# A change to a kernel

A Trainium2 kernel in raw Bass. Each change is traced through the code before it is run; then its result is given, and at the end why.

## The inputs

From the reference program:

~~~python
D_MODEL = 1024
BATCH = 1
SEQ = 512
DEPTH = 2
DEC_BATCH = 1
DEC_SEQ = 64
PAST_LEN = 256
CHUNK = 64
N_A = DEPTH // 2
N_B = DEPTH - N_A
POOL_WINDOWS = (2, 4, 8, 16)
POOL_GROUPS = len(POOL_WINDOWS)
POOL_WIDTH = D_MODEL // 2
POOL_GROUP_DIM = POOL_WIDTH // POOL_GROUPS
POOL_HIST = max(POOL_WINDOWS) - 1
FOX_HEAD_DIM = 64
FOX_WIDTH = D_MODEL // 2
FOX_HEADS = FOX_WIDTH // FOX_HEAD_DIM
MEM_TOKENS = 256
MEM_HEADS = 4
MEM_WIDTH = D_MODEL // 2
MEM_HEAD_DIM = MEM_WIDTH // MEM_HEADS
MIX_WIDTH = POOL_WIDTH + MEM_WIDTH
D_FF = ((8 * D_MODEL // 3 + 255) // 256) * 256
Q_BLOCK = 128
EPS = 1e-6
FORGET_BIAS_INIT = 3.0
FOX_SCALE = FOX_HEAD_DIM ** -0.5
MEM_SCALE = MEM_HEAD_DIM ** -0.5
kernel_name = 'yoco_pool_fox_stream_step'
_drawn_inputs = setup_inputs
def setup_inputs(seed: int = 0) -> dict:
    key = jax.random.key(seed)
    ks = iter(jax.random.split(key, 40))
    D = D_MODEL
    def nrm(shape, scale=1.0):
        return scale * jax.random.normal(next(ks), shape, jnp.float32)
    def gain(shape):
        return 1.0 + nrm(shape, 0.05)
    inp = {}
    inp['x_prompt'] = nrm((BATCH, SEQ, D))
    inp['x_sample'] = nrm((DEC_BATCH, DEC_SEQ, D))
    inp['state_pool'] = nrm((N_A, DEC_BATCH, POOL_HIST, POOL_WIDTH))
    inp['cache_fox_k'] = nrm((DEC_BATCH, PAST_LEN, FOX_HEADS, FOX_HEAD_DIM))
    inp['cache_fox_v'] = nrm((DEC_BATCH, PAST_LEN, FOX_HEADS, FOX_HEAD_DIM))
    inp['cache_fox_logf'] = jax.nn.log_sigmoid(FORGET_BIAS_INIT + nrm((DEC_BATCH, PAST_LEN, FOX_HEADS)))
    inp['cache_mem_k'] = nrm((DEPTH, DEC_BATCH, MEM_TOKENS, MEM_HEADS, MEM_HEAD_DIM))
    inp['cache_mem_v'] = nrm((DEPTH, DEC_BATCH, MEM_TOKENS, MEM_HEADS, MEM_HEAD_DIM))
    inp['mem_prompt'] = nrm((BATCH, MEM_TOKENS, D))
    inp['g_mix'] = gain((DEPTH, D))
    inp['w_in'] = nrm((DEPTH, D, MIX_WIDTH), D ** -0.5)
    inp['w_out'] = nrm((DEPTH, MIX_WIDTH, D), MIX_WIDTH ** -0.5)
    inp['q_norm_mem'] = gain((DEPTH, MEM_HEAD_DIM))
    inp['g_mem'] = gain((DEPTH, D))
    inp['w_mem_kv'] = nrm((DEPTH, D, 2 * MEM_WIDTH), D ** -0.5)
    inp['k_norm_mem'] = gain((DEPTH, MEM_HEAD_DIM))
    inp['w_pool'] = nrm((N_A, POOL_GROUPS, POOL_GROUP_DIM, POOL_GROUP_DIM), POOL_GROUP_DIM ** -0.5)
    inp['pool_scale'] = 1.0 + nrm((N_A, POOL_WIDTH), 0.1)
    inp['q_norm_fox'] = gain((N_B, FOX_HEAD_DIM))
    inp['g_kv'] = gain((D,))
    inp['w_kv'] = nrm((D, 2 * FOX_WIDTH + FOX_HEADS), D ** -0.5)
    inp['k_norm_fox'] = gain((FOX_HEAD_DIM,))
    inp['b_f'] = FORGET_BIAS_INIT + nrm((FOX_HEADS,), 0.1)
    inp['g_ffn'] = gain((DEPTH, D))
    inp['w_gu'] = nrm((DEPTH, D, 2 * D_FF), D ** -0.5)
    inp['w_down'] = nrm((DEPTH, D_FF, D), D_FF ** -0.5)
    return inp
def setup_inputs(seed=0):
    import zlib
    import numpy as np
    out = dict(_drawn_inputs(seed))
    spreads = {}
    factors = {'cache_fox_logf': 7.337, 'q_norm_mem': 8.0, 'q_norm_fox': 7.929}
    for name, (base, spread) in spreads.items():
        noise = np.random.default_rng([zlib.crc32(name.encode()), seed]).standard_normal(out[name].shape)
        drawn = base * np.exp(spread * noise) if base else spread * noise
        out[name] = __import__('jax').numpy.asarray(drawn.astype(out[name].dtype))
    for name, factor in factors.items():
        out[name] = (out[name] * factor).astype(out[name].dtype)
    return out
~~~

## The kernel

This version passes the check below. Parts that the changes do not touch are left out, as marked.

~~~python
from contextlib import ExitStack
import numpy as np
import concourse.bass as bass
from concourse import mybir
F32 = mybir.dt.float32
F32R = mybir.dt.float32r
BF16 = mybir.dt.bfloat16
ACT = mybir.ActivationFunctionType
ALU = mybir.AluOpType
AX = mybir.AxisListType
P = 128
EPS = 1e-6
# ... lines 13 to 16 left out
def at(base, per=0, i=0):
# ... lines 18 to 20 left out
class Step:
    def __init__(self, kind=None, p=None, g=None, view=None, ncol=None, moving=None, evac=None, c=None,
                 first=None, xs=None, layer=None, s=None, buf=None, width=None, m=None, n=None, gain=None,
# ... lines 24 to 26 left out
        self.kind = kind
# ... lines 28 to 30 left out
        self.ncol = ncol
# ... lines 32 to 34 left out
        self.first = first
        self.xs = xs
        self.layer = layer
        self.s = s
        self.buf = buf
        self.width = width
# ... lines 41 to 47 left out
        self.jobs = jobs
        self.ys = ys
        self.y = y
        self.mh = mh
        self.r = r
        self.which = which
# ... lines 54 to 57 left out
        self.rjob = rjob
        self.j = j
        self.att = att
# ... lines 61 to 63 left out
        self.per = per
        self.nq = nq
        self.nk = nk
        self.last = last
def encoder_kernel(nc, ins, outs):
    x_prompt, x_sample = ins["x_prompt"], ins["x_sample"]
    D = x_prompt.shape[2]
    L = x_prompt.shape[1]
    LS = x_sample.shape[1]
    T = L + LS
    KC = D // P
    DEPTH = ins["w_in"].shape[0]
    FF = ins["w_down"].shape[1]
    FC = FF // P
    MT_TOK = ins["mem_prompt"].shape[1]
    MK = MT_TOK // P
    HIST = ins["state_pool"].shape[2]
    PAST = ins["cache_fox_k"].shape[1]
    PK = PAST // P
    FH = ins["cache_fox_k"].shape[2]
    FD = ins["cache_fox_k"].shape[3]
    W2 = D // 2
    HC = W2 // P
    HALF = T // 2
    TT = L // P
    NT = TT + 1
    assert L % P == 0 and LS == 64 and DEPTH == 2 and HC == 4 and FD == 64 and FC % 2 == 0
    assert TT == 4 and MK == 2 and PK == 2 and HALF <= 512
    SUB = [(FC + 3 - s) // 4 for s in range(4)]
    SUB0 = [sum(SUB[:s]) for s in range(4)]
# ... lines 94 to 100 stand in the diff
    def take(what, n=1):
        count[what] += n
        if what == "job":
            for m in range(count["job"] - n, count["job"]):
                units_before[m] = count["unit"]
        return count[what] - n
    def add(kind, **f):
        s = Step(kind=kind, **f)
        steps.append(s)
        return s
    def panel(view, nk, ncol=P):
        p = take("panel")
        panel_shape.append((nk, ncol))
        return p
    def group(view, ncol, moving, evac, **f):
        p = panel(view, KC, ncol)
        g = take("acc")
        add("group", p=p, g=g, view=view, ncol=ncol, moving=moving, **f)
        add("evac", p=p, g=g, evac=evac, **f)
        return g
    def square(buf, c, g, width):
        return add("square", s=take("sq"), buf=buf, c=c, g=g, width=width).s
    def norm(s, buf, c, gain, width, block):
        n = add("norm", s=s, m=take("job"), n=take("normed"), buf=buf, c=c, gain=gain,
                width=width, block=block, layer=layer).n
        sq_of_norm[n] = s
        return n
    def turn(name, **f):
        return add("turn", name=name, m=take("job"), **f).m
    def store(name, **f):
        return add("store", name=name, o=take("store"), **f).o
    def resid(layer, which, nsub, pbase):
        f = dict(layer=layer, which=which, nsub=nsub, p=pbase, g=take("acc", KC), o=count["store"],
                 final=layer == DEPTH - 1 and which == "down", body=4 if nsub == 1 else 2)
        if f["final"]:
            f.update(m=take("job", KC))
        else:
            f.update(xs=take("xs", KC), s=take("sq", KC), z=take("zero"), rjob=rjob[0])
        add("resid", **f)
    rjob = [0]
    marks = {}
    def colsof(w, n0, n1):
        return lambda: w[:, :, n0:n1]
    w_in = [ins["w_in"][i].rearrange("(k p) n -> p k n", p=P) for i in range(DEPTH)]
    w_out = [ins["w_out"][i].rearrange("(k p) n -> p k n", p=P) for i in range(DEPTH)]
    w_mem = [ins["w_mem_kv"][i].rearrange("(k p) n -> p k n", p=P) for i in range(DEPTH)]
# ... lines 147 to 166 stand in the diff
        for n in range(len(rows) + 3):
            if n < len(rows):
# ... lines 169 to 296 stand in the diff
        if layer == 0:
            assert count["ys"] == KC
        resid(layer, "out", 1, p)
        p = count["panel"]
        for n in range(2 * FC):
            panel(None, KC)
        add("up", layer=layer, p=p, g=take("acc", 2 * FC), j=take("h", FC), xs=layer * 2 * KC + KC,
            m=take("job"), r=take("r"), s=count["sq"])
        rjob[0] = count["job"] - 1
        p = count["panel"]
        for n in range(KC):
            for s in range(4):
                panel(None, SUB[s])
        resid(layer, "down", 4, p)
        xsq_of[layer + 1] = count["sq"]
    NPANEL = count["panel"]
# ... lines 313 to 317 left out
    with ctx:
        def place(name, shape, dt, offset):
            return nc.alloc_sbuf_tensor_at(name, shape, dt, offset=offset)
        XB = KC * T * 4
        o_x = base
        o_xh = o_x + XB
        o_hh = o_xh + 2 * XB
        o_hl = o_hh + FC * T * 4
# ... lines 326 to 349 left out
        SQ = small("SQ", [P, 2, T], F32)
        ACC = small("ACC", [P, T], F32)
        TG = small("TG", [P, T], F32)
        TU = small("TU", [P, T], F32)
        TGU = [TG, TU]
        IDENT = small("IDENT", [P, P], F32)
        ONES = small("ONES", [P, P], F32)
        BLK = small("BLK", [P, P], F32)
        IDB = small("IDB", [P, P], BF16)
        MASK = small("MASK", [P, P], BF16)
        NVEC = 8 * 7 + 4 + HC + 2
        VROW = small("VROW", [NVEC, P], F32)
        VEC = small("VEC", [P, NVEC], F32)
# ... lines 363 to 370 left out
        G_MIX, G_FFN, G_KV, G_MEM = 0, 16, 32, 40
# ... lines 372 to 374 left out
        c0 = o_xh
        MB = KC * MT_TOK * 4
        MH = place("MH", [P, KC, MT_TOK], F32R, a0)
        ML = place("ML", [P, KC, MT_TOK], F32R, b0)
        MTR = place("MTR", [P, KC, MT_TOK], F32, a0 + MB)
        MRAW = place("MRAW", [P, MK, D], F32, b0 + MB)
        UW = HIST + L + HIST + LS
# ... lines 382 to 385 left out
        WP = place("WP", [P, HC, P], F32, o_l3)
        TRI = place("TRI", [P, L], F32, o_l3 + (NT + PK) * 96 * 4)
        assert o_l3 + (NT + PK) * 96 * 4 + L * 4 <= o_hl
        ZQ = place("ZQ", [P, HC, T], F32, b0 + 2 * MB)
# ... lines 390 to 392 left out
        SEL = place("SEL", [96, FH, P], BF16, o_cfv + PK * W2 * 4)
        assert o_cfv + PK * W2 * 4 + FH * P * 2 <= o_raw
        PR = place("PR", [P, 3, 512], F32, a0)
        FT = place("FT", [96, L + PAST + LS], F32, a0)
        PT = place("PT", [P, 2, 512], F32, b0)
        STG = [place("STG0", [P, NT, P], F32, b0 + MB + 4096), place("STG1", [P, NT, P], F32, b0 + 4096)]
        CMK = place("CMK", [P, MK, W2], F32, a0 + MB)
        CFK = place("CFK", [P, PK, W2], F32, a0 + MB + 4096)
        PST = place("PST", [HIST, 2, W2], F32, a0 + MB + 4096)
        CMV = place("CMV", [P, MK, W2], F32, b0 + MB)
        XR = place("XR", [P, TT, D], F32, o_hh)
        XRS = place("XRS", [LS, D], F32, o_hl)
        FK = place("FK", [P, HC, T], F32, c0)
        PW = place("PW", [P, 2, UW], F32, c0)
        o_vt = c0 + HC * T * 4
        VT = place("VT", [P, NT, W2], F32, o_vt)
        MKTOK = place("MKTOK", [P, MK, W2], F32, o_vt)
        PD = place("PD", [P, 2, T], F32, o_vt + 4096)
        o_c1 = o_vt + NT * W2 * 4
        CFKT = place("CFKT", [P, HC, PAST], F32, o_c1)
        MKT = place("MKT", [P, HC, MT_TOK], F32, o_c1 + 4096)
        MV = place("MV", [P, MK, W2], F32, o_c1 + 8192)
        CMKT = place("CMKT", [P, HC, MT_TOK], F32, o_c1 + 12288)
        YST = [place(f"YST{k}", [P, NT, P], F32, c0 + k * NT * P * 4) for k in range(2)]
        assert o_c1 + 16384 <= o_hh
        LG = small("LG", [P, 6, NT, FH], F32)
        ACCP = ctx.enter_context(nc.psum_tensor("ACCP", [P, 2, 2, 512], F32))
        MISC = ctx.enter_context(nc.psum_tensor("MISC", [P, 2, 2, 512], F32))
        def sem(name):
# ... lines 422 to 425 left out
        misc_done, misc_free = sem("misc_done"), sem("misc_free")
        sq_ready, sq_free = sem("sq_ready"), sem("sq_free")
        half_taken = sem("half_taken")
        xh_ready, xl_ready = sem("xh_ready"), sem("xl_ready")
        yh_ready, yl_ready = sem("yh_ready"), sem("yl_ready")
        mh_ready, ml_ready = sem("mh_ready"), sem("ml_ready")
        r_ready, rm_ready = sem("r_ready"), sem("rm_ready")
        ln_done = sem("ln_done")
        inv_ready, normed = sem("inv_ready"), sem("normed")
# ... lines 435 to 442 left out
        mem_stored, misc_stored = sem("mem_stored"), sem("misc_stored")
# ... lines 444 to 460 left out
        def r_scale(act, a, m, r):
            for k, (lo, hi) in enumerate(halves(T)):
                a.activation(R[:, lo:hi], MISC[:, m % 2, k, 0:hi - lo], ACT.Ln, bias=EPSC[:, 0:1], scale=1.0 / D)\
                    .then_inc(misc_free if k else ln_done, 1)
            act.wait_ge(misc_free, m + 1)
            a.activation(R[:], R[:], ACT.Exp, scale=-0.5).then_inc(r_ready, 1)
        def evac(s, dve, v):
            dve.wait_ge(panel_used, s.p + 1)
            ps = ACCP[:, s.g % 2]
            if s.evac in ("mk", "mv"):
                dve.wait_ge(rm_ready, s.layer + 1)
                dst = MKT[:, s.c] if s.evac == "mk" else TGU[s.c % 2][:, 0:MT_TOK]
                v.tensor_tensor(dst, ps[:, 0, 0:MT_TOK], RM[:], ALU.mult).then_inc(acc_free, 1)
# ... lines 474 to 481 left out
            if s.evac == "gate":
                for b, (lo, hi) in enumerate(halves(T)):
                    v.tensor_tensor(TG[0:FH, lo:hi], ps[0:FH, b, 0:hi - lo], R[0:FH, lo:hi], ALU.mult).then_inc(f_evac, 1)
                dve.wait_ge(f_evac, 2)
                dve.wait_ge(clf_loaded, 32)
                v.tensor_scalar(TG[0:FH], TG[0:FH], BF[:, 0:1], None, ALU.add).then_inc(acc_free, 1)
                return
            dst = {"q": ZQ[:, s.c], "fq": FQ[:, s.c], "fk": FK[:, s.c], "fv": TGU[s.c % 2][:]}[s.evac]
# ... lines 490 to 498 stand in the diff
            dve.wait_ge(consts_dve, DVE_CONSTS)
            sums = U[:, s.c]
            for n in range(s.c + 1):
                lo = 2 ** (n + 1) - 1
                if done:
                    dve.wait_ge(window_done, done)
                v.tensor_tensor(PW[:, n % 2, lo:UW], sums[:, lo:UW], sums[:, lo - 2 ** n:UW - 2 ** n], ALU.add).then_inc(window_done, 1)
                done += 1
                sums = PW[:, n % 2]
            if s.n >= 2:
                dve.wait_ge(pool_mm, s.n - 1)
            dve.wait_ge(window_done, done)
            d, u = PD[:, s.n % 2], U[:, s.c]
            q0, s0 = HIST, 2 * HIST + L
            v.scalar_tensor_tensor(d[:, w - 1:L], sums[:, q0 + w - 1:q0 + L], 1.0 / w, u[:, q0 + w - 1:q0 + L], ALU.mult, ALU.subtract).then_inc(window_done, 1)
            v.scalar_tensor_tensor(d[:, L:T], sums[:, s0:s0 + LS], 1.0 / w, u[:, s0:s0 + LS], ALU.mult, ALU.subtract).then_inc(window_done, 1)
# ... lines 515 to 525 stand in the diff
            dve.wait_ge(recip_ready, r.u + 1)
            pr = PR[0:r.nq, r.u % 3, 0:r.nk]
            v.tensor_scalar(pr, pr, STAT[0:r.nq, 2, r.u % 4:r.u % 4 + 1], None, ALU.mult).then_inc(probs_normed, 1)
        @block.sync
        def _(sp):
            def load(p, src, per=0, i=0):
                nk, ncol = panel_shape[p]
                src = src if not callable(src) else src()
                if p >= RAW_SLOTS:
                    sp.wait_ge(lo_ready, at(p - RAW_SLOTS + 1, per, i))
                sp.dma_start(RAW[:, p % RAW_SLOTS, 0:nk, 0:ncol], src).then_inc(raw_loaded[p % RAW_SLOTS], 16)
            for s in steps:
                if s.kind == "group":
                    load(s.p, s.view)
# ... lines 540 to 555 left out
        def _(gp):
# ... lines 557 to 632 left out
        def _(act):
# ... lines 634 to 648 left out
            def split_hi(q, per=0, i=0):
                if q >= NPANEL:
                    return
                nk, ncol = panel_shape[q]
# ... lines 653 to 660 left out
            for s in steps:
                if s.kind == "group":
                    split_hi(s.p + 2)
                elif s.kind == "turn":
# ... lines 665 to 687 left out
                    elif s.name in ("cmk", "cfk"):
                        dst = CMKT if s.name == "cmk" else CFKT
                        a.activation(dst[:], ps.rearrange("p b (k t) -> p (b k) t", t=2 * P), ACT.Copy).then_inc(misc_free, 1)
                    elif s.name == "state":
                        a.activation(PST[:], ps[0:HIST], ACT.Copy).then_inc(misc_free, 1)
                    elif s.name == "fk":
# ... lines 694 to 696 left out
                        a.activation(st[:, 0:TT], ps[:, 0].rearrange("p (t c) -> p t c", c=P), ACT.Copy).then_inc(ln_done, 1)
                        a.activation(st[0:LS, TT], ps[0:LS, 1, 0:P], ACT.Copy).then_inc(misc_free, 1)
                    elif s.name == "fv":
                        if s.c == 0:
                            act.wait_ge(mem_stored, 32 * DEPTH)
                        a.activation(VT[:, 0:TT, s.c * P:(s.c + 1) * P], ps[:, 0].rearrange("p (t c) -> p t c", c=P), ACT.Copy).then_inc(ln_done, 1)
                        a.activation(VT[0:LS, TT, s.c * P:(s.c + 1) * P], ps[0:LS, 1, 0:P], ACT.Copy).then_inc(misc_free, 1)
                    elif s.name == "gate":
                        act.wait_ge(consts_dve, DVE_CONSTS)
                        a.activation(LG[:, 1, 0:TT], ps[:, 0, 0:TT * FH].rearrange("p (t h) -> p t h", h=FH), ACT.Copy).then_inc(ln_done, 1)
                        a.activation(LG[0:LS, 1, TT], ps[0:LS, 0, TT * FH:NT * FH], ACT.Copy).then_inc(misc_free, 1)
                elif s.kind == "square":
                    if s.g is not None:
                        act.wait_ge(acc_free, s.g + 1)
                        src = BUF[s.buf][:, s.c]
                    else:
                        act.wait_ge(misc_free, NT + 1)
                        src = X[:, s.c]
                    if s.s >= 2:
                        act.wait_ge(sq_free, s.s - 1)
                    a.activation(SQ[:, s.s % 2, 0:s.width], src, ACT.Square).then_inc(sq_ready, 1)
                elif s.kind == "split_x0":
                    a.activation(XH[:, s.c], X[:, s.c], ACT.Copy, scale=VEC[:, G_MIX + s.c:G_MIX + s.c + 1]).then_inc(xh_ready, 1)
                elif s.kind == "split_kv":
# ... lines 721 to 733 stand in the diff
                        r_scale(act, a, s.m, s.r)
                    else:
                        a.activation(RM[:], MISC[:, s.m % 2, 0, 0:MT_TOK], ACT.Ln, bias=EPSC[:, 0:1], scale=1.0 / D).then_inc(misc_free, 1)
                        act.wait_ge(misc_free, s.m + 1)
                        a.activation(RM[:], RM[:], ACT.Exp, scale=-0.5).then_inc(rm_ready, 1)
                elif s.kind == "norm":
                    act.wait_ge(misc_done, s.m + 1)
                    n = FD if s.block else P
                    hv = halves(s.width)
                    for k, (lo, hi) in enumerate(hv):
                        a.activation(SQ[:, s.s % 2, lo:hi], MISC[:, s.m % 2, k, 0:hi - lo], ACT.Ln, bias=EPSC[:, 0:1], scale=1.0 / n)\
                            .then_inc(misc_free if k == len(hv) - 1 else ln_done, 1)
                    act.wait_ge(misc_free, s.m + 1)
                    a.activation(SQ[:, s.s % 2, 0:s.width], SQ[:, s.s % 2, 0:s.width], ACT.Exp, scale=-0.5).then_inc(inv_ready, 1)
                elif s.kind == "pool":
                    act.wait_ge(pool_mm, s.n + 1)
                    for k, (lo, hi) in enumerate(halves(T)):
                        a.activation(HH[:, s.c, lo:hi], ACCP[:, s.g % 2, k, 0:hi - lo], ACT.Copy, scale=VEC[:, PSC + s.c:PSC + s.c + 1])\
                            .then_inc(yh_ready if k else ln_done, 1)
                elif s.kind == "log_sigmoid":
                    act.wait_ge(gate_steps, 1)
                    a.activation(LG[:, 3], LG[:, 2], ACT.Exp, scale=-1.0).then_inc(gate_act, 1)
                    act.wait_ge(gate_steps, 2)
                    a.activation(LG[:, 5], LG[:, 4], ACT.Ln).then_inc(gate_act, 1)
                elif s.kind == "cumsum":
# ... lines 759 to 770 stand in the diff
                                 accum_out=STAT[0:r.nq, 1, r.u % 4:r.u % 4 + 1]).then_inc(probs_ready, 1)
                elif s.kind == "turn_probs":
                    r = s.r
                    act.wait_ge(probs_turned, r.u + 1)
                    if r.u >= 2:
                        act.wait_ge(pv_done, r.u - 1)
                    ps = MISC[:, 1, r.u % 2].rearrange("p (k q) -> p k q", q=P)
                    pt = PT[:, r.u % 2].rearrange("p (k q) -> p k q", q=P)
                    full = r.nk // P
                    rest = r.nk % P
                    a.activation(pt[:, 0:full, 0:r.nq], ps[:, 0:full, 0:r.nq], ACT.Copy).then_inc(ln_done if rest else pt_ready, 1)
                    if rest:
                        a.activation(pt[0:rest, full, 0:r.nq], ps[0:rest, full, 0:r.nq], ACT.Copy).then_inc(pt_ready, 1)
                elif s.kind == "values" and s.r.last:
# ... lines 785 to 787 left out
                    a.activation(HH[:, c, 0:L], ACCP[:, r.g % 2, 0, 0:L], ACT.Copy).then_inc(ln_done, 1)
                    a.activation(HH[:, c, L:T], ACCP[:, r.g % 2, 1, 0:LS], ACT.Copy).then_inc(yh_ready, 1)
                elif s.kind == "resid":
                    gain = (G_FFN + KC * s.layer) if s.which == "out" else (G_MIX + KC)
                    if s.which == "out":
                        act.wait_ge(mem_stored, 32 * (s.layer + 1))
# ... lines 794 to 858 left out
        def _(dve):
# ... lines 860 to 871 left out
            def split_lo(q, per=0, i=0):
                if q >= NPANEL:
                    return
                nk, ncol = panel_shape[q]
                dve.wait_ge(hi_ready, at(q + 1, per, i))
                v.tensor_tensor(WL[:, q % SPLIT_SLOTS, 0:nk, 0:ncol], RAW[:, q % RAW_SLOTS, 0:nk, 0:ncol],
                                WH[:, q % SPLIT_SLOTS, 0:nk, 0:ncol], ALU.subtract).then_inc(lo_ready, 1)
            def split_lo_x(dst, x, gain, hi):
                return v.scalar_tensor_tensor(dst, x, gain, hi, ALU.mult, ALU.subtract)
            def sum_squares(q, width, first, acc, per=0, i=0):
                dve.wait_ge(sq_ready, at(q + 1, per, i))
                if first:
                    return v.tensor_copy(acc, SQ[:, q % 2, 0:width]).then_inc(sq_free, 1)
                dve.wait_ge(sq_free, at(q, per, i))
                return v.tensor_tensor(acc, acc, SQ[:, q % 2, 0:width], ALU.add).then_inc(sq_free, 1)
            split_lo(0)
            split_lo(1)
            for s in steps:
                if s.kind == "group":
                    split_lo(s.p + 2)
                elif s.kind == "square" and s.g is None:
                    sum_squares(s.s, T, s.c == 0, ACC[:])
                elif s.kind == "split_x0":
                    dve.wait_ge(xh_ready, s.xs + 1)
                    split_lo_x(XL[:, s.c], X[:, s.c], VEC[:, G_MIX + s.c:G_MIX + s.c + 1], XH[:, s.c]).then_inc(xl_ready, 1)
                elif s.kind == "split_kv":
# ... lines 898 to 908 stand in the diff
                            "mk": VEC[:, KN_M + s.layer:KN_M + s.layer + 1], "fk": VEC[:, KN_F:KN_F + 1]}[s.gain]
                    b = BUF[s.buf][:, s.c]
                    if s.n == 0:
                        dve.wait_ge(gate_act, 2)
# ... lines 913 to 918 stand in the diff
                    dve.wait_ge(misc_free, s.m)
                    y = LG[:, 1]
                    v.scalar_tensor_tensor(LG[:, 2], y, -1.0, y, ALU.mult, ALU.max).then_inc(gate_steps, 1)
                    dve.wait_ge(gate_act, 3)
                    v.tensor_scalar(LG[:, 4], LG[:, 3], 1.0, None, ALU.add).then_inc(gate_steps, 1)
                    dve.wait_ge(gate_steps, 2)
                    v.scalar_tensor_tensor(LG[:, 3], LG[:, 4], -1.0, LG[:, 3], ALU.add, ALU.subtract).then_inc(gate_steps, 1)
# ... lines 926 to 936 left out
                    for j in range(3):
                        v.tensor_copy(L3[:, 0:NT, 32 * j:32 * j + FH], LG[:, 0]).then_inc(gate_steps, 1)
                        v.tensor_copy(L3[:, NT:NT + PK, 32 * j:32 * j + FH], CL[:]).then_inc(gate_steps, 1)
                elif s.kind == "cumsum":
                    dve.wait_ge(misc_free, s.m + 1)
# ... lines 942 to 1030 left out
        def _(pe):
            t = nc.tensor
            def product(p, g, nk, ncol, hi, lo, width, k0, first, last, per=0, i=0, ready=None):
# ... lines 1034 to 1036 left out
                for k in range(nk):
                    if ready is not None:
                        pe.wait_ge(*ready[k])
                    for n, (w, m) in enumerate(((WH, hi), (WH, lo), (WL, hi))):
                        for b, (c0_, c1_) in enumerate(hv):
                            done = last and k == nk - 1 and n == 2
# ... lines 1043 to 1051 left out
            def turn_blocks(m, blocks):
                for k, (dst, src, n) in enumerate(blocks):
                    last = t.transpose(dst, src, IDENT[0:n, 0:n])
                last.then_inc(misc_done, 1)
            def sums(m, mat, src, width, waits):
                hv = halves(width)
                for k, (lo, hi) in enumerate(hv):
                    last = t.matmul(MISC[:, m % 2, k, 0:hi - lo], mat[:], src[:, lo:hi], start=True, stop=True)
# ... lines 1060 to 1062 left out
            for s in steps:
                if s.kind == "group":
                    hi, lo, sem_, width = moving_of(s.moving)
# ... lines 1066 to 1068 left out
                elif s.kind == "turn":
# ... lines 1070 to 1099 left out
                    elif s.name == "state":
                        blocks = []
                        for w in range(2):
                            c_ = L if w == 0 else HIST + L + LS
# ... lines 1104 to 1130 left out
                elif s.kind == "pool":
# ... lines 1132 to 1134 left out
                    for k, (lo, hi) in enumerate(halves(T)):
                        last = t.matmul(ACCP[:, s.g % 2, k, 0:hi - lo], WP[:, s.c], PD[:, s.n % 2, lo:hi], start=True, stop=True)
# ... lines 1137 to 1147 left out
                elif s.kind == "scores":
# ... lines 1149 to 1157 left out
                    S = MISC[0:r.nq, 0, r.u % 2]
                    if r.att == "mem":
                        kt = MKT if r.t < TT else CMKT
                        last = t.matmul(S[:, 0:r.nk], ZQ[:, r.h, q0:q0 + r.nq], kt[:, r.h], start=True, stop=True)
                    else:
                        rows = slice(r.e * FD, (r.e + 1) * FD)
# ... lines 1164 to 1171 left out
                        fq = r.t * P if r.t < TT else L + PAST
# ... lines 1173 to 1176 left out
                        last = t.matmul(S[:, r.nk - r.nq:r.nk], IDB[:, 0:r.nq], MASK[:, 0:r.nq], start=False, stop=True)
                    last.then_inc(scores_ready, 1)
                elif s.kind == "turn_probs":
# ... lines 1180 to 1183 left out
                    for k in range(0, r.nk, P):
                        n = min(P, r.nk - k)
                        last = t.transpose(MISC[0:n, 1, r.u % 2, k:k + r.nq], PR[0:r.nq, r.u % 3, k:k + n], IDENT[0:r.nq, 0:r.nq])
                    last.then_inc(probs_turned, 1)
                elif s.kind == "values":
# ... lines 1189 to 1192 left out
                    if r.att == "mem":
                        vt = MV if r.t < TT else CMV
                        tiles = [(vt[:, k, r.h * P:(r.h + 1) * P], P) for k in range(MK)]
                        rows = slice(0, P)
                    else:
# ... lines 1198 to 1202 left out
                        rows = slice(r.e * FD, (r.e + 1) * FD)
                    o = ACCP[rows, r.g % 2, 0, r.t * P:(r.t + 1) * P] if r.t < TT else ACCP[rows, r.g % 2, 1, 0:LS]
                    for k, (vk, n) in enumerate(tiles):
                        last = t.matmul(o, vk, PT[0:n, r.u % 2, k * P:k * P + r.nq], start=k == 0, stop=k == len(tiles) - 1)
                    last.then_inc(pv_done, 1)
                elif s.kind == "resid":
# ... lines 1209 to 1219 left out
                    def body(i, first, s=s, ready=ready):
                        nb, ns = s.body, s.nsub
                        for k in range(nb):
                            pe.wait_ge(acc_free, at(s.g + k - 1, nb, i))
                            for q in range(ns):
                                nk = KC if ns == 1 else SUB[q]
# ... lines 1226 to 1251 left out
def kernel(**inputs):
    import concourse.bacc as bacc
    from concourse.bass_utils import run_bass_kernel_spmd
    B, L, D = inputs["x_prompt"].shape
    DB, LS, _ = inputs["x_sample"].shape
    NA, _, HIST, PW = inputs["state_pool"].shape
    _, _, FH, FD = inputs["cache_fox_k"].shape
    DEPTH, _, M, MHEADS, MD = inputs["cache_mem_k"].shape
# ... lines 1260 to 1268 left out
    for name in _INS:
        a = np.ascontiguousarray(inputs[name])
        arrays[f"in_{name}"] = a
        ins[name] = nc.dram_tensor(f"in_{name}", a.shape, mybir.dt.from_np(a.dtype), kind="ExternalInput").ap()
# ... lines 1273 to 1276 left out
~~~

## The check

Each version is built for the chip and then run in the instruction-level simulator with its race detector on. The run must end, and the outputs must be finite and agree with the reference within bounds. A version can fail by a data race, a semaphore race, a deadlock, NaN or inf, wrong values, a read of memory that it has not written, or a refusal by the build. The simulator fills memory that was never written with NaN and refuses most reads of bytes that still belong to an earlier tile. The race detector takes semaphore waits and drains, with what follows from them, as order. Queue order serves between TensorE's matmuls and transposes, except in the row-tile case below; on another engine it does not order a compute instruction's write after an earlier compute instruction's read, whatever the distance. It also counts as data races, when nothing orders them, two engines on one PSUM bank and 32-partition quadrant, reads included; two matmuls from different row tiles of one tiling mode into one bank and quadrant; and two Pool instructions in which different Q7 cores both read or both write the same 16 partitions, the cores being counted from each operand's start partition. A wait on an engine's compute instruction covers its earlier compute instructions. Most reads of SBUF or PSUM bytes last written under another tensor's name are refused, padding included.

## Change 1, to the kernel above

~~~diff
--- before.py
+++ after.py
@@ -94,7 +94,7 @@
     assert sum(SUB) == FC and max(SUB) <= KC
     steps = []
     count = {"panel": 0, "acc": 0, "job": 0, "sq": 0, "x": 0, "xs": 0, "ys": 0, "unit": 0,
-             "normed": 0, "load": 0, "store": 0, "zero": 0, "r": 0, "silu": 0, "h": 0, "rm": 0, "pool": 0}
+             "normed": 0, "load": 0, "store": 0, "zero": 0, "win": 0, "r": 0, "silu": 0, "h": 0, "rm": 0, "pool": 0}
     panel_shape = []
     units_before, jobs_before, sq_before, sq_of_norm, rows_by_unit = {}, {}, {}, {}, {}
     branch_acc = {}
@@ -147,20 +147,20 @@
     w_kv = ins["w_kv"].rearrange("(k p) n -> p k n", p=P)
     w_gu = [ins["w_gu"][i].rearrange("(k p) n -> p k n", p=P) for i in range(DEPTH)]
     w_down = [ins["w_down"][i].rearrange("(k p) n -> p k n", p=P) for i in range(DEPTH)]
-    def attend(kind, layer, heads):
-        units = [(h, t) for h in heads for t in range(NT)]
+    def attend(layer, branches):
+        units = [(kind, h, t) for kind, heads in branches for h in heads for t in range(NT)]
         u0 = take("unit", len(units))
-        per = 1 if kind == "mem" else 2
         rows = []
-        for n, (h, t) in enumerate(units):
+        for n, (kind, h, t) in enumerate(units):
+            per = 1 if kind == "mem" else 2
             c = h // per
             if h % per == 0 and t == 0:
                 g = take("acc")
                 y = take("ys")
             keys = MT_TOK if kind == "mem" else (P * (t + 1) if t < TT else PAST + LS)
             rows_by_unit[u0 + n] = Step(kind="unit", att=kind, u=u0 + n, h=h, t=t, c=c, e=h % per, per=per,
-                             nq=P if t < TT else LS, nk=keys, g=g, y=y,
-                             first=n == 0, last=(h % per == per - 1 and t == NT - 1), layer=layer)
+                                        nq=P if t < TT else LS, nk=keys, g=g, y=y, first=n == 0,
+                                        last=(h % per == per - 1 and t == NT - 1), layer=layer)
             rows.append(rows_by_unit[u0 + n])
             branch_acc[layer, c + (HC if kind == "mem" else 0)] = g
         jobs_before[u0], sq_before[u0] = count["job"], count["sq"]
@@ -169,128 +169,149 @@
                 add("scores", r=rows[n])
             if 0 <= n - 2 < len(rows):
                 add("turn_probs", r=rows[n - 2])
+            if n < len(rows):
+                add("exp", r=rows[n])
             if 0 <= n - 3 < len(rows):
                 add("values", r=rows[n - 3])
     xsq_of = {}
     for layer in range(DEPTH):
+        fill, pend = [], []
+        def spread(n):
+            for _ in range(min(n, len(fill))):
+                fill.pop(0)()
+        def follow(c):
+            for z in [z for z in pend if z[0] <= c]:
+                pend.remove(z)
+                z[1](c)
+        def normed_head(kind, c, g, width, then=None):
+            def squares(turn_):
+                s = square(kind, c, g, width)
+                norms.append(lambda: norm(s, kind, c, kind, width, kind in ("fq", "fk")))
+                if then is not None:
+                    thens.append(then)
+            return squares
+        def step_group(n, make):
+            before = [z for z in pend if z[0] <= n and z[2] == "sq"][:1]
+            for z in before:
+                pend.remove(z)
+                z[1](n)
+            make()
+            for z in [z for z in pend if z[0] <= n and z[2] != "sq"]:
+                pend.remove(z)
+                z[1](n)
+            while norms:
+                done = norms.pop(0)()
+                if thens:
+                    f = thens.pop(0)
+                    if f is not None:
+                        pend.append((n + 1, f(done), "turn"))
+        norms, thens = [], []
         if layer == 0:
             turn("vectors")
             for t in range(NT):
                 turn("x", t=t)
             for c in range(KC):
+                add("split_x0", c=c, xs=take("xs"))
+            for c in range(KC):
                 square("x0", c, None, T)
-                add("split_x0", c=c, xs=take("xs"), s=count["sq"] - 1)
             xsq_of[0] = count["sq"]
         add("load_mem", layer=layer, p=count["panel"])
-        if layer == 0:
-            for t in range(MK):
-                turn("mem", t=t, layer=layer)
-            add("mem_split", layer=layer, s=take("sq", KC), jobs=count["job"])
-        order = list(range(HC, 2 * HC)) + list(range(HC))
-        pend = []
-        xsq = xsq_of[layer]
+        def mem_split(c):
+            return lambda: add("mem_split", layer=layer, c=c, s=take("sq"), jobs=marks["memt", layer])
+        now = 0
+        order = [c for k in range(HC) for c in ((HC - 1 - k, HC + k) if layer == 0 else (HC + k, k))]
         for n, c in enumerate(order):
             kind = "q" if c >= HC else ("u" if layer == 0 else "fq")
-            late = pend.pop(0) if n >= 2 and pend else None
-            if late:
-                s = square(late[0], late[1], late[2], T)
-            g = group(colsof(w_in[layer], c * P, (c + 1) * P), P, "x", kind, c=c % HC,
-                      first=n == 0, xs=layer * 2 * KC, layer=layer)
-            if n == 0:
-                rjob[0] = take("job")
-                steps.insert(len(steps) - 1, Step(kind="r", m=rjob[0], r=take("r"), s=xsq))
-            if n == 1 and layer == 1:
+            def make(n=n, c=c, kind=kind):
+                g = group(colsof(w_in[layer], c * P, (c + 1) * P), P, "x", kind, c=c % HC,
+                          first=n == 0, xs=layer * 2 * KC, layer=layer)
+                if n == 0:
+                    rjob[0] = take("job")
+                    steps.insert(len(steps) - 1, Step(kind="r", m=rjob[0], r=take("r"), s=xsq_of[layer]))
+                if kind == "u":
+                    def windows(turn_):
+                        pn = take("pool")
+                        add("windows", c=c, n=pn, g=count["acc"], o=take("win", c + 4))
+                        def product_(turn_):
+                            branch_acc[0, c] = take("acc")
+                            add("pool", c=c, g=branch_acc[0, c], y=take("ys"), n=pn)
+                        pend.append((turn_ + 1, product_, "pool"))
+                    pend.append((n + 1, windows, "win"))
+                else:
+                    pend.append((n + 2, normed_head(kind, c % HC, g, T, None), "sq"))
+            step_group(now, make)
+            now += 1
+            if n == 0 and layer == 0:
+                marks["hist"] = turn("hist")
+            if n == 1:
                 for t in range(MK):
                     turn("mem", t=t, layer=layer)
-                add("mem_split", layer=layer, s=take("sq", KC), jobs=count["job"])
-            if kind != "u":
-                pend.append((kind, c % HC, g))
-            if late:
-                norm(s, late[0], late[1], late[0], T, late[0] == "fq")
-        if layer == 1:
-            for c in range(KC):
-                add("split_kv", c=c, ys=take("ys"))
-        add("rm", m=take("job"), r=take("rm"))
+                marks["memt", layer] = count["job"]
+                fill += [mem_split(c_) for c_ in range(KC)]
+                fill.append(lambda: add("load_caches", layer=layer, m=marks["memt", layer], mh=(layer + 1) * KC))
+                fill.append(lambda: add("rm", m=take("job"), r=take("rm")))
+                if layer == 1:
+                    fill += [lambda c_=c_: add("split_kv", c=c_, ys=take("ys")) for c_ in range(KC)]
+            if n >= 1:
+                spread(2 if layer == 0 else 3)
+        for c in [c_ for k in range(HC) for c_ in (k, HC + k)]:
+            kind = "mk" if c < HC else "mv"
+            def make(c=c, kind=kind):
+                g = group(colsof(w_mem[layer], c * P, (c + 1) * P), P, "m", kind, c=c % HC,
+                          first=c == 0, xs=layer * KC, layer=layer)
+                if kind == "mk":
+                    pend.append((now + 1, normed_head("mk", c, g, MT_TOK,
+                                                      lambda n_: lambda turn_: turn("mk", c=c, n=n_, layer=layer)), "sq"))
+                else:
+                    pend.append((now + 1, lambda turn_: turn("mv", c=c % HC, g=g, layer=layer), "turn"))
+            step_group(now, make)
+            now += 1
+            spread(1)
         if layer == 0:
-            marks["hist"] = turn("hist")
-        heads = pend
-        pend = []
-        for c in range(2 * HC):
-            kind = "mk" if c < HC else "mv"
-            ready_ = [z for z in pend if z[0] == "mk" and z[3] <= c]
-            late = heads.pop(0) + (T,) if heads else ((ready_[0][0], ready_[0][1], ready_[0][2], MT_TOK) if ready_ else None)
-            if late:
-                s = square(late[0], late[1], late[2], late[3])
-            if ready_ and late[0] == "mk":
-                pend.remove(ready_[0])
-            g = group(colsof(w_mem[layer], c * P, (c + 1) * P), P, "m", kind, c=c % HC,
-                      first=c == 0, xs=layer * KC, layer=layer)
-            if layer == 0 and c >= 2 and c < 2 + HC:
-                branch_acc[0, c - 2] = take("acc")
-                add("pool", c=c - 2, g=branch_acc[0, c - 2], y=take("ys"), n=take("pool"))
-            if late:
-                n = norm(s, late[0], late[1], late[0], late[3], late[0] == "fq")
-                if late[0] == "mk":
-                    pend.append(("mkt", late[1], n, c + 1))
-            for z in [z for z in pend if z[3] <= c and z[0] in ("mv", "mkt")]:
-                if z[0] == "mv":
-                    turn("mv", c=z[1], g=z[2], layer=layer)
-                else:
-                    turn("mk", c=z[1], n=z[2], layer=layer)
-                pend.remove(z)
-            pend.append((kind, c % HC, g, c + 1))
-        assert not heads
-        for kd, cc, gg, late in sorted(pend, key=lambda z: z[0] != "mk"):
-            if kd == "mk":
-                n = norm(square("mk", cc, gg, MT_TOK), "mk", cc, "mk", MT_TOK, False)
-                turn("mk", c=cc, n=n, layer=layer)
-            elif kd == "mv":
-                turn("mv", c=cc, g=gg, layer=layer)
-            else:
-                turn("mk", c=cc, n=gg, layer=layer)
-        mem_jobs = count["job"]
-        store("mem", layer=layer, m=mem_jobs)
-        add("load_caches", layer=layer, m=mem_jobs, p=count["panel"], mh=(layer + 1) * KC)
-        turn("cmk", layer=layer)
-        if layer == 0:
+            assert not fill
             turn("state")
             store("state", m=count["job"])
+            turn("cmk", layer=layer)
+            while pend:
+                step_group(now, lambda: None)
+                now += 1
+            store("mem", layer=layer, m=count["job"])
         else:
-            pend = []
-            for c in range(2 * HC + 1):
+            for c in [2 * HC] + [c_ for k in range(HC) for c_ in (k, HC + k)]:
                 kind = "fk" if c < HC else ("fv" if c < 2 * HC else "gate")
-                early = [z for z in pend if z[0] == "fk" and z[3] <= c]
-                if early:
-                    s = square("fk", early[0][1], early[0][2], T)
                 ncol = P if c < 2 * HC else FH
-                g = group(colsof(w_kv, c * P, c * P + ncol), ncol, "y", kind, c=c % HC,
-                          first=c == 0, xs=0, layer=layer)
-                for z in [z for z in pend if z[3] <= c]:
-                    kd, cc, gg, late = z
-                    if kd == "fk":
-                        n = norm(s, "fk", cc, "fk", T, True)
-                        pend.append(("fkt", cc, n, c + 1))
-                    elif kd == "fkt":
-                        m = turn("fk", c=cc, n=gg, o=count["store"])
-                        store("fk", c=cc, m=m)
-                    elif kd == "fv":
-                        turn("fv", c=cc, g=gg)
-                    pend.remove(z)
-                pend.append((kind, c % HC, g, c + 1))
-            for kd, cc, gg, late in pend:
-                if kd == "fv":
-                    turn("fv", c=cc, g=gg)
-                elif kd == "fkt":
-                    m = turn("fk", c=cc, n=gg, o=count["store"])
-                    store("fk", c=cc, m=m)
+                def make(c=c, kind=kind, ncol=ncol):
+                    spread(len(fill))
+                    g = group(colsof(w_kv, c * P, c * P + ncol), ncol, "y", kind, c=c % HC,
+                              first=kind == "gate", xs=0, layer=layer)
+                    def stored(n_):
+                        def turned(turn_):
+                            m = turn("fk", c=c, n=n_)
+                            store("fk", c=c, m=m)
+                        return turned
+                    if kind == "fk":
+                        pend.append((now + 1, normed_head("fk", c, g, T, stored), "sq"))
+                    elif kind == "fv":
+                        pend.append((now + 1, lambda turn_: turn("fv", c=c % HC, g=g), "turn"))
+                    else:
+                        def gates(turn_):
+                            turn("gate", g=g)
+                            add("log_sigmoid", m=count["job"])
+                            store("logf")
+                            turn("cfk")
+                            turn("cmk", layer=layer)
+                            pend.append((turn_ + 2, lambda t_: add("cumsum", m=take("job")), "cumsum"))
+                        pend.append((now + 1, gates, "turn"))
+                step_group(now, make)
+                now += 1
+                if c == HC:
+                    store("mem", layer=layer, m=count["job"])
+                    marks["mem_stored"] = True
+            while pend:
+                step_group(now, lambda: None)
+                now += 1
             store("fv", m=count["job"])
-            turn("gate", g=g)
-            add("log_sigmoid", m=count["job"])
-            store("logf")
-            turn("cfk")
-            add("cumsum", m=take("job"))
-            attend("fox", layer, range(FH))
-        attend("mem", layer, range(HC))
+        attend(layer, [("mem", range(HC))] if layer == 0 else [("mem", range(HC)), ("fox", range(FH))])
         p = count["panel"]
         for n in range(KC):
             panel(None, KC)
@@ -490,9 +511,9 @@
             for b, (lo, hi) in enumerate(halves(T)):
                 v.tensor_tensor(dst[:, lo:hi], ps[:, b, 0:hi - lo], R[:, lo:hi], ALU.mult)\
                     .then_inc(acc_free if b else half_taken, 1)
-        def pool(s, dve, v):
+        def windows(s, dve, v):
             w = WINDOWS[s.c]
-            done = window_base[s.c]
+            done = s.o
             dve.wait_ge(acc_free, s.g)
             dve.wait_ge(misc_free, marks["hist"] + 1)
             dve.wait_ge(pads_ready, 1)
@@ -515,11 +536,11 @@
             v.tensor_tensor(d[:, 0:w - 1], sums[:, q0:q0 + w - 1], INVC[:, s.c, 0:w - 1], ALU.mult).then_inc(window_done, 1)
             dve.wait_ge(window_done, done + 3)
             v.tensor_tensor(d[:, 0:w - 1], d[:, 0:w - 1], u[:, q0:q0 + w - 1], ALU.subtract).then_inc(pooled_in, 1)
+        def pool(s, dve, v):
             dve.wait_ge(yh_ready, s.y + 1)
             for b, (lo, hi) in enumerate(halves(T)):
                 v.scalar_tensor_tensor(HL[:, s.c, lo:hi], ACCP[:, s.g % 2, b, 0:hi - lo], VEC[:, PSC + s.c:PSC + s.c + 1],
                                        HH[:, s.c, lo:hi], ALU.mult, ALU.subtract).then_inc(acc_free if b else half_taken, 1)
-        window_base = [sum(g + 1 + 3 for g in range(c)) for c in range(HC)]
         def scale_probs(r, dve, v):
             dve.wait_ge(probs_ready, r.u + 1)
             v.reciprocal(STAT[0:r.nq, 2, r.u % 4:r.u % 4 + 1], STAT[0:r.nq, 1, r.u % 4:r.u % 4 + 1]).then_inc(recip_ready, 1)
@@ -721,13 +742,11 @@
                     a.activation(HH[:, s.c], X[:, s.c], ACT.Copy, scale=VEC[:, G_KV + s.c:G_KV + s.c + 1]).then_inc(yh_ready, 1)
                 elif s.kind == "mem_split":
                     act.wait_ge(misc_free, s.jobs)
-                    for c in range(KC):
-                        q = s.s + c
-                        if q >= 2:
-                            act.wait_ge(sq_free, q - 1)
-                        a.activation(SQ[:, q % 2, 0:MT_TOK], MTR[:, c], ACT.Square).then_inc(sq_ready, 1)
-                        v = G_MEM + KC * s.layer + c
-                        a.activation(MH[:, c], MTR[:, c], ACT.Copy, scale=VEC[:, v:v + 1]).then_inc(mh_ready, 1)
+                    if s.s >= 2:
+                        act.wait_ge(sq_free, s.s - 1)
+                    a.activation(SQ[:, s.s % 2, 0:MT_TOK], MTR[:, s.c], ACT.Square).then_inc(sq_ready, 1)
+                    v = G_MEM + KC * s.layer + s.c
+                    a.activation(MH[:, s.c], MTR[:, s.c], ACT.Copy, scale=VEC[:, v:v + 1]).then_inc(mh_ready, 1)
                 elif s.kind in ("r", "rm"):
                     act.wait_ge(misc_done, s.m + 1)
                     if s.kind == "r":
@@ -759,12 +778,12 @@
                     act.wait_ge(misc_done, s.m + 1)
                     a.activation(FT[:, 0:L], MISC[0:96, s.m % 2, 0], ACT.Copy).then_inc(ln_done, 1)
                     a.activation(FT[:, L:], MISC[0:96, s.m % 2, 1, 0:PAST + LS], ACT.Copy).then_inc(misc_free, 1)
-                elif s.kind == "scores":
+                elif s.kind == "exp":
                     r = s.r
                     act.wait_ge(max_ready, r.u + 1)
                     if r.u >= 3:
                         act.wait_ge(probs_turned, r.u - 2)
-                    if r.first and r.att == "fox":
+                    if r.first and r.layer == 1:
                         act.wait_ge(f_steps, F_STEPS)
                     a.activation(PR[0:r.nq, r.u % 3, 0:r.nk], MISC[0:r.nq, 0, r.u % 2, 0:r.nk], ACT.Exp,
                                  bias=STAT[0:r.nq, 0, r.u % 4:r.u % 4 + 1],
@@ -898,11 +917,10 @@
                     dve.wait_ge(yh_ready, s.ys + 1)
                     split_lo_x(HL[:, s.c], X[:, s.c], VEC[:, G_KV + s.c:G_KV + s.c + 1], HH[:, s.c]).then_inc(yl_ready, 1)
                 elif s.kind == "mem_split":
-                    for c in range(KC):
-                        sum_squares(s.s + c, MT_TOK, c == 0, TG[:, 0:MT_TOK])
-                        dve.wait_ge(mh_ready, KC * s.layer + c + 1)
-                        vv = G_MEM + KC * s.layer + c
-                        split_lo_x(ML[:, c], MTR[:, c], VEC[:, vv:vv + 1], MH[:, c]).then_inc(ml_ready, 1)
+                    sum_squares(s.s, MT_TOK, s.c == 0, TG[:, 0:MT_TOK])
+                    dve.wait_ge(mh_ready, KC * s.layer + s.c + 1)
+                    vv = G_MEM + KC * s.layer + s.c
+                    split_lo_x(ML[:, s.c], MTR[:, s.c], VEC[:, vv:vv + 1], MH[:, s.c]).then_inc(ml_ready, 1)
                 elif s.kind == "norm":
                     dve.wait_ge(inv_ready, s.n + 1)
                     gain = {"q": GQ[:, s.layer:s.layer + 1], "fq": GQ[:, 2:3],
@@ -913,6 +931,8 @@
                     v.scalar_tensor_tensor(b, b, gain, SQ[:, s.s % 2, 0:s.width], ALU.mult, ALU.mult).then_inc(sq_free, 1)
                 elif s.kind == "evac":
                     evac(s, dve, v)
+                elif s.kind == "windows":
+                    windows(s, dve, v)
                 elif s.kind == "pool":
                     pool(s, dve, v)
                 elif s.kind == "log_sigmoid":
~~~

### Trace

1. Hunks in order.
   - Counters: adds "win".
   - `attend`: takes several branches and emits "exp" as its own step (PR, MISC bank, STAT).
   - Layer schedule: `fill`, `pend`, `step_group`. Layer 0 emits all "split_x0" before all "square"; `mem_split`, `rm`, `load_caches`, `split_kv` are spread among the w_in groups; "windows" and all but the last "pool" move into the w_in phase; w_mem and w_kv groups are reordered; stores and cmk/cfk turns move.
   - `pool` splits into `windows` (PW, PD, window_done base from `s.o`) and `pool` (HL).
   - ACT: one `mem_split` per c; "exp" replaces the ACT "scores" branch; the f_steps wait is keyed on layer 1.
   - DVE: one `mem_split` per c, and a "windows" branch.

2. Window counts. `o=take("win", c + 4)`: the layer-0 order is c = 3,4,2,5,1,6,0,7, so the u groups come as 3,2,1,0 and take 7,6,5,4. `windows` adds c+1 sums on window_done and then three more increments, two printed d writes and the INVC product, with the wait `done + 3`. That is c+4 for each c, so bases 0,7,13,18 agree with the new order. The closure binds c through `make`'s default argument. The count closes.

3. Fill. In layer 0 the list is 8 `mem_split`, `load_caches`, `rm` = 10 entries; `spread(2)` runs for n=1..7, giving 14 places. In layer 1 it is 18 entries against 21. All are emitted before the first w_mem group, so `rm` precedes the first mk evac and its `rm_ready` wait.

4. TG as running sum of the memory squares. Could an evac write TG between two mem_splits? During w_in the kinds are q, u and fq, whose destinations are ZQ, U and FQ. TG is written by mv, fv and gate, all later than `rm`'s job. The interleaving itself does not clobber TG.

5. SQ slots. `square` takes s, then `make` emits a group, then win/pool/turn steps, then the norm. `spread` runs only after `step_group`, so no other square lands between a square and its norm. In the ACT branch the wait `sq_free, s.s - 1` still guards the slot. This closes.

6. Layer-0 start. Before, step c was `square("x0", c, None, T)` followed by "split_x0". The ACT branch for the square holds `act.wait_ge(misc_free, NT + 1)` ahead of reading X; the branch for split_x0 is only `a.activation(XH[:, s.c], X[:, s.c], ACT.Copy, scale=VEC[...]).then_inc(xh_ready, 1)`, with no wait of its own. Jobs are 0 for "vectors" and 1..NT for the x turns, so with NT = 5 the wait is misc_free >= 6: exactly the last x turn's evacuation.

7. After the change the ACT order is turn x t=0..4, split_x0 c=0..7, then square c=0. Is anything left to order split_x0 c=0 after the writes of X? It reads all T columns of X, so it also reads those of t=4. The body of the "x" turn is left out, so which engine writes X is not printed. If DVE writes it, ACT has no wait in split_x0. If ACT writes it, queue order remains, and the Trainium skill says for VectorE that same-engine read-after-write without a semaphore returns stale data; for ScalarE it gives the accumulator-output case. The kernel itself waits `misc_free, s.m + 1` between its Ln and Exp on ACT. A hidden wait in the x turn could cover this, though the square's own wait would then have been needless. DVE's `dve.wait_ge(xh_ready, s.xs + 1)` comes after the unordered read and cannot cure it.

8. PW and PD in the new place. `c0 = o_xh`; `PW = place("PW", [P, 2, UW], F32, c0)`; `o_hh = o_xh + 2 * XB`, with XB = 8*576*4 = 18432 bytes. The gap of 2*XB fits two [P, KC, T] fp32 tensors, by name and size XH and XL; their own place lines are left out. UW = 15+512+15+64 = 606, so PW covers c0 to c0+4848. XH[:, c] is 2304 bytes, so PW would lie on XH chunks 0, 1 and part of 2. PD starts at o_vt+4096 = c0 + 4*576*4 + 4096 = c0+13312, within XH chunks 5 to 7.

9. Who still reads XH then? Formerly "pool" was emitted in the w_mem loop from c >= 2, after every w_in group. Now the group at now=0 (c=3) appends `(1, windows, "win")`. At now=1, `make` emits group c=4, and windows for c=3 follows. It waits `acc_free, s.g` with g = 2, then misc_free for hist, pads_ready and consts_dve, then writes PW[:, 0]. The six w_in groups at now=2..7 still take moving "x", all KC chunks, on TensorE.

10. Is the PW write ordered against them? The DVE waits listed cover only the first two groups. Group 2 on PE needs its panel and its accumulator slot, which becomes free with evac 0; nothing in `windows` waits for `panel_used` of later groups. So group 2's reads of XH and DVE's write of PW are unordered. Groups issued later would read bytes overwritten with window sums, under another tensor's name, and give a wrong u and q as well. Nothing rewrites XH before layer 0's residual.

11. Remaining places. The first "exp" in layer 1 is a mem unit and waits F_STEPS early, which is conservative; cumsum is emitted before `attend`, so the wait can be met. "exp" follows turn_probs n-2 and waits `probs_turned, r.u - 2`, whose turn is already issued on PE at step n-1. The "fk" turn no longer carries `o` and `load_caches` no longer carries `p`; the lines that would use them are left out.

12. Weighing. First in execution is split_x0 reading X without the misc_free wait that the preceding square used to supply. Second is PW/PD written over the XH region while six w_in groups still need it, which would be a race with the next group and a read of foreign bytes after it. Both point to unordered accesses first. Leftover doubt: hidden waits in the x turn and the unseen placement of XH. Forecast: a data race.

Verdict before the run: it fails with a data race (chance of passing: 6 in 100).

### Result

The version failed with a data race.

~~~text
RaceCondition: Single-core race (core 0)
READ(X_49) without proper synchronization with prior op WRITE(X_49) which is Activation instruction #25, but this READ is only synchronized with Activation instructions through #24.
Prior Instruction I-591 : ACT Activation wait:S[misc_done]>=5 out=[dt.float32@X_49_set+384:[[4608, 128], [576, 8], [1, 128]]] in=[dt.float32@MISC_set:[[2048, 128], [1, 1024]], 0, 1, 0] func=ActivationFunctionType.Copy  update:S[misc_free]++1
Current Instruction I-594 : ACT Activation out=[dt.float32r@XH_50_set:[[4608, 128], [1, 576]]] in=[dt.float32@X_49_set:[[4608, 128], [1, 576]], 0, dt.float32@VEC_69_set:[[66, 128], [1, 1]], 0] func=ActivationFunctionType.Copy  update:S[xh_ready]++1
~~~

## Trying a fix

Step 7 found it: I-594, the first `split_x0`, reads X_49 unordered after I-591, Activation #25; only #24 is covered. It needs the square's `misc_free` wait. Steps 8 to 10 name a second unordered overlap; PW and PD move to likely idle chunks of HL and HH.

~~~diff
--- before.py
+++ after.py
@@ -425,9 +425,9 @@
         XRS = place("XRS", [LS, D], F32, o_hl)
         FK = place("FK", [P, HC, T], F32, c0)
-        PW = place("PW", [P, 2, UW], F32, c0)
+        PW = place("PW", [P, 2, UW], F32, o_hl + HC * T * 4)
         o_vt = c0 + HC * T * 4
         VT = place("VT", [P, NT, W2], F32, o_vt)
         MKTOK = place("MKTOK", [P, MK, W2], F32, o_vt)
-        PD = place("PD", [P, 2, T], F32, o_vt + 4096)
+        PD = place("PD", [P, 2, T], F32, o_hh + HC * T * 4)
         o_c1 = o_vt + NT * W2 * 4
         CFKT = place("CFKT", [P, HC, PAST], F32, o_c1)
@@ -738,4 +738,5 @@
                     a.activation(SQ[:, s.s % 2, 0:s.width], src, ACT.Square).then_inc(sq_ready, 1)
                 elif s.kind == "split_x0":
+                    act.wait_ge(misc_free, NT + 1)
                     a.activation(XH[:, s.c], X[:, s.c], ACT.Copy, scale=VEC[:, G_MIX + s.c:G_MIX + s.c + 1]).then_inc(xh_ready, 1)
                 elif s.kind == "split_kv":
~~~

The wait for six `misc_free` increments covers every X turn. PW takes 4848 bytes and PD 4608, each inside 9216 bytes of chunks 4 to 7, which layer 0 likely fills with branch outputs only in attention; the `hist` wait also follows the XR reads under PD. XH then survives all w_in groups. The risk is an unprinted tensor there, or a hidden wait count tied to the old step order; a pass is somewhat more likely than not. Chance of passing: 66 in 100.

The patched version passed the check.

The run confirms that the three edits together pass the check; the patched version was not run on a chip. The wait cures the named fault and adds no order beyond need: `split_x0` reads every column of X. It gives up no part of the change. The moves of PW and PD, which no run tested alone, rest on left-out placements of HH, HL and XH, a guess the passing run does not contradict.

## Why change 1 failed

The rule is the check's: queue order on ACT does not order a read after an earlier write, so a semaphore wait or a drain must cover the write. Before the change, the `act.wait_ge(misc_free, NT + 1)` of `square` stood ahead of each `split_x0` and covered the writes of X.

For a chip the Trainium skill measured stale same-engine reads on VectorE, and on ScalarE for an accumulator output used as the next op's `scale`. Harm in this exact shape is unclear.

The trace in hindsight. The forecast was right. Steps 6 and 7 decided it, and the message settles step 7's open doubts: ACT writes X, and no hidden wait covers the read.

Step 5 is false at "`spread` runs only after `step_group`": the w_kv `make` calls `spread(len(fill))` between a square and its norm. It emits nothing there, since 18 entries meet 21 places in layer 1.

Steps 8 to 10 rest on the left-out placement of XH. The printed row step of 4608 elements confirms its 18432 bytes, not its address. That second overlap was never run alone; the patched version puts PW and PD at `HC * T * 4` bytes past `o_hl` and `o_hh`, outside the region at `c0`.

To carry over. When steps are reordered within one engine's queue, list which step's wait used to stand ahead of each access to a shared buffer, and check that a wait or a drain that covers the earlier conflicting access still comes before it, in that step or in one ahead of it. Outside TensorE this holds even if both accesses are on the same engine.
